# A change to a kernel

A Trainium2 kernel in raw Bass. Each change is traced through the code before it is run; then its result is given, and at the end why.

## The inputs

From the reference program:

~~~python
D_MODEL = 1024
BATCH = 1
SEQ = 128
DEPTH = 2
DEC_BATCH = 1
DEC_SEQ = 128
PAST_LEN = 128
GRID_W = 64
N_EVEN = (DEPTH + 1) // 2
N_ODD = DEPTH // 2
HEAD_DIM = 64
NAT_HEADS = 8
NAT_WIN_H = 8
NAT_WIN_W = 16
DIFF_HEADS = 4
NAT_WIDTH = NAT_HEADS * HEAD_DIM
DIFF_WIDTH = DIFF_HEADS * 2 * HEAD_DIM
EVEN_IN = 3 * NAT_WIDTH + 3 * DIFF_WIDTH
EVEN_OUT = NAT_WIDTH + DIFF_WIDTH
ROPE_THETA = 10000.0
Q_BLOCK = 128
DN_HEADS = 8
DN_DK = 128
DN_DV = 128
DN_QK_WIDTH = DN_HEADS * DN_DK
DN_WIDTH = DN_HEADS * DN_DV
DN_CONV_CH = 2 * DN_QK_WIDTH + DN_WIDTH
DN_CONV = 3
DN_CHUNK = 64
ODD_IN = DN_CONV_CH + 4 * DN_HEADS + DN_WIDTH
N_EXPERTS = 16
N_GROUPS = 4
EXPERTS_PER_GROUP = N_EXPERTS // N_GROUPS
TOP_K = 2
EXPERT_FF = 512
ALPHA = (2 * DEPTH) ** 0.25
BETA = (8 * DEPTH) ** -0.25
EPS = 1e-5
kernel_name = 'nat_diffattn_deltanet_moe_diffusion_step'
F32 = jnp.float32
~~~

The reference program's inputs, by name, type and shape:

~~~text
x_prompt: float32 [1, 128, 1024]
x_sample: float32 [1, 128, 1024]
cache_nat_k: float32 [1, 1, 128, 8, 64]
cache_nat_v: float32 [1, 1, 128, 8, 64]
cache_diff_k: float32 [1, 1, 128, 4, 2, 64]
cache_diff_v: float32 [1, 1, 128, 4, 128]
state_delta: float32 [1, 1, 2, 8, 128, 128]
c: float32 [1, 1024]
c_ctx: float32 [1024]
w_in_even: float32 [1, 1024, 3072]
w_out_even: float32 [1, 1024, 1024]
nat_bias: float32 [1, 8, 15, 31]
diff_lam: float32 [1, 4, 64]
diff_subln: float32 [1, 128]
w_in_odd: float32 [1, 1024, 4128]
conv_odd: float32 [1, 3, 3072]
a_log_odd: float32 [1, 2, 8]
dt_bias_odd: float32 [1, 2, 8]
onorm_odd: float32 [1, 128]
w_out_odd: float32 [1, 1024, 1024]
ada_w: float32 [2, 1024, 6144]
ada_b: float32 [2, 6144]
ln_g: float32 [2, 2, 1024]
ln_b: float32 [2, 2, 1024]
router_w: float32 [1024, 16]
router_b: float32 [16]
moe_wg: float32 [2, 16, 1024, 512]
moe_wu: float32 [2, 16, 1024, 512]
moe_wd: float32 [2, 16, 512, 1024]
~~~

## The kernel

This version passes the check below. Parts that the changes do not touch are left out, as marked.

~~~python
from contextlib import ExitStack
import math
import concourse.bass as bass
from concourse import mybir
P = 128
D = 1024
KC = D // P
T = 256
SLOT = 4096
RING = 6
DEPTH = 2
N_EXP = 16
FF = 512
FC = FF // P
HEADS = 8
# ... lines 16 to 23 left out
LEVELS = 7
BIG = 1e30
F32 = mybir.dt.float32
ALU = mybir.AluOpType
ACT = mybir.ActivationFunctionType
AX = mybir.AxisListType.X
# ... lines 30 to 36 stand in the diff
EVEN_W = {"rope_c": (0, 64), "rope_s": (64, 128), "window": (128, 256)}
PARAM_W = {}
_at = 0
for _n, _w in (("cond", KC * 2), ("ada_b", 192), ("ln_g", 4 * 16), ("ln_b", 4 * 16), ("router", KC * 16),
# ... lines 41 to 45 left out
def build_program(nc, slots, x_t, consts, even_consts, params, nat_kc, nat_vc, diff_kc, diff_vc, nat_bias, lam_in, state0,
                  y_out, nk_out, nv_out, dk_out, dv_out, st_out):
    ctx = ExitStack()
    with ctx:
# ... lines 50 to 53 left out
        act_t = sb("act_t", [P, KC, T])
# ... lines 55 to 58 left out
        arena = sb("arena", [P, 17408])
# ... lines 60 to 62 left out
        bank = [ctx.enter_context(nc.psum_tensor(f"bank{i}", [P, 512], F32)) for i in range(8)]
        def c_(name):
            a, b = CONST_W[name]
            return cst[:, a:b]
# ... lines 67 to 72 left out
        ident = c_("ident")
        sems = {}
        def S(name):
            if name not in sems:
                sems[name] = ctx.enter_context(nc.semaphore(name))
            return sems[name]
# ... lines 79 to 108 left out
        sp_x, sp_a, sp_b, g_tok, beta, nbeta, egc, kdec = (take(32) for _ in range(8))
# ... lines 110 to 114 left out
        o_d = sb("o_delta", [P, 2, 1024])
        ada_acc = o_d[:, :, :].rearrange("p b (s n) -> p b s n", s=2)
        a_at = [0]
        def ar(n, reset=False):
            if reset:
                a_at[0] = 0
            a_at[0] += n
            assert a_at[0] <= 17408, a_at[0]
            return arena[:, a_at[0] - n:a_at[0]]
# ... lines 124 to 138 left out
        xg = ar(5120, True).rearrange("p (c n) -> p c n", c=KC)
        ys = arena[:, 0:4096].rearrange("p (t n) -> p t n", t=4)
        yt = ar(5120).rearrange("p (c n) -> p c n", c=KC)
# ... lines 142 to 146 left out
        gate_t = ar(1024).rearrange("p (t n) -> p t n", t=4)
        sg = ar(1024).rearrange("p (b n) -> p b n", b=2)
        he = ar(1024).rearrange("p (b n) -> p b n", b=2)
        sg2, he2 = ar(512), ar(512)
        y_tok = arena[:, 0:2048].rearrange("p (s n) -> p s n", s=2)
        dqkv = ar(6144, True).rearrange("p (s n) -> p s n", s=2)
        dgate = ar(2048).rearrange("p (s n) -> p s n", s=2)
        qk_t = ar(4096).rearrange("p (w s h n) -> p w s h n", w=2, s=2, h=HEADS)
        work_at = a_at[0]
        zpad = ar(3 * 260).rearrange("p (b s n) -> p b s n", b=3, s=2)
        conv_o = ar(3 * 256).rearrange("p (b s n) -> p b s n", b=3, s=2)
# ... lines 158 to 175 stand in the diff
        class Chain:
            def __init__(self, eng, name):
                self.eng, self.sem, self.n = eng, S(name), 0
            def link(self, ins):
                ins.then_inc(self.sem, 1)
                self.n += 1
                self.eng.wait_ge(self.sem, self.n)
            def post(self, ins):
                ins.then_inc(self.sem, 1)
                self.n += 1
# ... lines 186 to 203 left out
        def ada_part(eng, ch, streams, job, chunks=range(KC)):
# ... lines 205 to 210 left out
            for c in chunks:
                for s in streams:
# ... lines 213 to 215 left out
                    elif eng is nc.gpsimd:
                        ch.link(eng.tensor_scalar(ada_prod[:, :], w[:, c, :], col, None, ALU.mult))
                        ins = eng.tensor_tensor(acc, acc, ada_prod[:, :], ALU.add)
                    else:
                        ins = eng.scalar_tensor_tensor(acc, w[:, c, :], col, acc, ALU.mult, ALU.add)
# ... lines 221 to 226 left out
            if 1 in streams and chunks[-1] == KC - 1:
                ada_wait(eng, job)
                eng.sem_inc(slot_free[k], 1)
        def ada_dve(dve, ch, job, chunks=range(KC)):
# ... lines 231 to 244 left out
        def ada_store(dve, job, bk):
            dve.wait_ge(S("ada_sums"), job + 1)
            sl = slice(8 * job, 8 * job + 8)
            dve.tensor_tensor(mod[:, sl], bk[:, 0:8], p_("ada_b")[:, sl], ALU.add).then_inc(S("ada_stored"), 1)
# ... lines 249 to 262 left out
        def ln_act(act, ch, site):
            act.wait_ge(S("ln_centred"), site + 1)
            act.activation(act_t[:, :, :], res[:, :, :], ACT.Square).then_inc(S("ln_sq"), 1)
# ... lines 266 to 268 left out
            act.activation(t, t, ACT.Exp, scale=-0.5).then_inc(S("ln_rstd"), 1)
        def ln_dve(dve, ch, site):
            dve.wait_ge(S("ln_mean"), site + 1)
            mean = bank[6][:, 0:T].unsqueeze(1).to_broadcast([P, KC, T])
            dve.tensor_tensor(res[:, :, :], res[:, :, :], mean, ALU.subtract).then_inc(S("ln_centred"), 1)
# ... lines 274 to 280 left out
            if site < 3:
# ... lines 282 to 287 left out
                dve.tensor_tensor(av, av, bcast(bm, P), ALU.add).then_inc(S("ln_h"), 1)
# ... lines 289 to 311 left out
        def transposes(pe, bk, srcs):
            for j, src in enumerate(srcs):
                last = pe.transpose(bk[:, j * P:(j + 1) * P], src, ident)
            return last
# ... lines 316 to 415 left out
        def moe_act(act, ch, layer, n0):
            L = layer
            act.wait_ge(S("logits"), L + 1)
            act.activation(scores, bank[0][:, 0:32], ACT.Exp, scale=-1.0).then_inc(S("sig_exp"), 1)
            for n in range(4):
                s, q = n // 2, n % 2
                act.wait_ge(S("htok_done"), 4 * L + n + 1)
                act.activation(h_tok[:, s, q * 512:(q + 1) * 512], bank[2 + n][:, :], ACT.Copy).then_inc(S("htok_copied"), 1)
            for c in range(KC):
                act.wait_ge(S("xg_done"), c + 1 + 8 * L)
                act.activation(xg[:, c, 0:512], bank[2 + c % 4][:, :], ACT.Copy).then_inc(S("xg_copied"), 1)
# ... lines 427 to 431 left out
            act.sem_inc(S("y_copied"), 4)
            def silu(i, n):
# ... lines 434 to 445 left out
                for m in range(2):
                    act.sem_inc(slot_free[at_ring(n0, 3 * n + m)[0]], 1)
            def y_copy(i, n):
# ... lines 449 to 455 left out
                act.sem_inc(slot_free[at_ring(n0, 3 * n + 2)[0]], 1)
# ... lines 457 to 469 left out
        def moe_dve(dve, ch, layer, n0):
# ... lines 471 to 515 left out
            dve.tensor_tensor(gates.rearrange("p (s e) -> p s e", s=2), r_a.rearrange("p (s e) -> p s e", s=2),
                              bcast(w2[:, 4:6], 16), ALU.mult).then_inc(S("gates_ready"), 1)
# ... lines 518 to 539 left out
                                      c_("tile4").unsqueeze(1).to_broadcast([P, 4, 4]), ALU.subtract))
# ... lines 541 to 552 left out
            def he_product(i, n):
# ... lines 554 to 558 left out
                second_round(dve, i, n, L, body, lambda: dve.sem_inc(S("round2"), N_R2))
# ... lines 560 to 576 left out
        def out_pe(pe, layer, n0):
            for q in range(2):
                k = wait_slot(pe, n0, q)
                w = ring[:, k, :].rearrange("p (c n) -> p c n", c=KC)
                for b in range(2):
                    for o in range(2):
                        m = 2 * b + o
                        for c in range(KC):
                            last = pe.matmul(bank[2 * q + b][:, o * T:(o + 1) * T], w[:, c, m * P:(m + 1) * P],
                                             act_t[:, c, :], start=(c == 0), stop=(c == KC - 1))
                    last.then_inc(S("mix_done"), 1)
        def out_dve(dve, ch, layer, n0):
            for q in range(2):
                for b in range(2):
                    dve.wait_ge(S("mix_done"), 4 * layer + 2 * q + b + 1)
                    for o in range(2):
                        for s in range(2):
                            c = 4 * q + 2 * b + o
                            r = res[:, c, s * P:(s + 1) * P]
                            last = dve.scalar_tensor_tensor(r, bank[2 * q + b][:, o * T + s * P:o * T + (s + 1) * P],
# ... lines 597 to 605 stand in the diff
                if i >= 2:
                    pe.wait_ge(S("tok_copied"), i - 1)
                for s in range(2):
                    last = pe.transpose(bank[4 + i % 2][:, s * P:(s + 1) * P], conv_o[:, i % 3, s, :], ident)
                last.then_inc(S("tok_done"), 1)
            for i in range(24):
# ... lines 612 to 615 left out
                for c in range(KC):
                    last = pe.matmul(bank[i % 3][:, 0:T], w[:, c, (i % 4) * P:(i % 4 + 1) * P], act_t[:, c, :],
# ... lines 618 to 635 left out
            for s in range(2):
                for c in range(KC):
                    last = pe.matmul(bank[6][:, s * 32:s * 32 + 32], act_t[:, c, s * P:(s + 1) * P],
                                     p_("w_ab")[:, c * 32:c * 32 + 32], start=(c == 0), stop=(c == KC - 1))
            last.then_inc(S("ab_done"), 1)
            ada_sum(pe, N_ADA - 1, bank[5])
            pe.wait_ge(S("g_ready"), 1)
            gv = g_tok.rearrange("p (s d h) -> p s d h", s=2, d=2)
            for i, (m, d) in enumerate((("le", 0), ("ge", 1), ("gt", 0), ("lt", 1))):
                last = pe.matmul(bank[7][:, i * 16:i * 16 + 16], c_(m), gv[:, :, d, :], start=True, stop=True)
# ... lines 646 to 648 left out
            for n in range(8):
                w, s, hq = n // 4, (n // 2) % 2, n % 2
                if n >= 4:
                    pe.wait_ge(S("qkt_copied"), n - 3)
                for j in range(4):
                    h = 4 * hq + j
                    last = pe.transpose(bank[n % 4][:, j * P:(j + 1) * P],
                                        dqkv[:, s, w * 1024 + h * P:w * 1024 + (h + 1) * P], ident)
# ... lines 657 to 750 stand in the diff
                for q in range(2):
                    for j in range(4):
                        c = 4 * q + j
                        last = pe.transpose(bank[2 * s + q][:, j * P:(j + 1) * P],
                                            o_d[:, s, c * P:(c + 1) * P], ident)
# ... lines 756 to 759 left out
        def delta_act(act, ch):
            ab = ab_raw.rearrange("p (s n) -> p s n", s=2)
            for i in range(24):
# ... lines 763 to 767 left out
                act.activation(zpad[:, i % 3, :, 1:129], bank[i % 3][:, 0:T].rearrange("p (s n) -> p s n", s=2),
                               ACT.Copy).then_inc(S("z_copied"), 1)
                if i % 4 == 3:
                    act.sem_inc(slot_free[at_ring(OIN0, 2 * (i // 4))[0]], 1)
# ... lines 772 to 776 left out
            for q in range(2):
# ... lines 778 to 781 left out
                act.sem_inc(slot_free[at_ring(OIN0, 2 * (6 + q))[0]], 1)
            act.wait_ge(S("sp_abs"), 1)
            ch.link(act.activation(sp_b, sp_b, ACT.Exp, scale=-1.0))
            act.activation(sp_b, sp_b, ACT.Ln, bias=1.0).then_inc(S("sp_ln"), 1)
            act.activation(beta.rearrange("p (s n) -> p s n", s=2), ab[:, :, 16:32], ACT.Exp, scale=-1.0)\
               .then_inc(S("beta_exp"), 1)
            act.activation(negA, p_("a_log"), ACT.Exp).then_inc(S("a_exp"), 1)
            act.wait_ge(S("qk_ss"), 1)
            ch.link(act.activation(qk_ss, qk_ss, ACT.Ln))
            act.activation(qk_ss, qk_ss, ACT.Exp, scale=-0.5).then_inc(S("qk_rs"), 1)
            act.wait_ge(S("gsum_done"), 1)
            gs = bank[7][:, 0:64].rearrange("p (i s h) -> p i s h", i=4, s=2)
            ev, kv = (x.rearrange("p (s d h) -> p s d h", s=2, d=2) for x in (egc, kdec))
            for i, (dst, d) in enumerate(((ev, 0), (ev, 1), (kv, 0), (kv, 1))):
                last = act.activation(dst[:, :, d, :], gs[:, i], ACT.Exp)
            last.then_inc(S("gsum_copied"), 1)
            act.wait_ge(S("gsum_copied"), 1)
            for n in range(8):
                w, s, hq = n // 4, (n // 2) % 2, n % 2
# ... lines 801 to 834 stand in the diff
            for s in range(2):
                for q in range(2):
                    act.wait_ge(S("dot_done"), 2 * s + q + 1)
                    act.activation(act_t[:, 4 * q:4 * q + 4, s * P:(s + 1) * P],
                                   bank[2 * s + q][:, :].rearrange("p (h n) -> p h n", h=4), ACT.Copy,
                                   scale=p_("onorm")).then_inc(S("dot_copied"), 1)
            act.wait_ge(S("dot_copied"), 4)
# ... lines 842 to 900 stand in the diff
            ab = ab_raw.rearrange("p (s n) -> p s n", s=2)
            cw = p_("conv").rearrange("p (i j) -> p i j", j=3)
            def to_tok(i):
                dve.wait_ge(S("tok_done"), i + 1)
                dve.tensor_copy(dqkv[:, :, i * P:(i + 1) * P], bank[4 + i % 2][:, 0:T].rearrange("p (s n) -> p s n", s=2))\
# ... lines 906 to 925 left out
            dve.wait_ge(S("ab_done"), 1)
# ... lines 927 to 936 left out
            dve.tensor_tensor(g_tok.rearrange("p (s n) -> p s n", s=2), sp_a.rearrange("p (s n) -> p s n", s=2),
                              negA.unsqueeze(1).to_broadcast([P, 2, 16]), ALU.mult).then_inc(S("g_ready"), 1)
            ch.link(dve.tensor_scalar(beta, beta, 1.0, None, ALU.add))
            ch.link(dve.reciprocal(beta, beta))
            ch.link(dve.tensor_scalar(nbeta, beta, -1.0, None, ALU.mult))
            ada_store(dve, N_ADA - 1, bank[5])
            dve.wait_ge(S("tok_copied"), 24)
            for s in range(2):
                qk = dqkv[:, s, 0:2048]
# ... lines 946 to 949 left out
            rv = qk_ss.rearrange("p (s w h) -> p s w h", s=2, w=2)
            ch.link(dve.tensor_scalar(rv[:, :, 0, :], rv[:, :, 0, :], float(P) ** -0.5, None, ALU.mult))
            for s in range(2):
# ... lines 953 to 1017 stand in the diff
                ch.link(dve.tensor_tensor(dsq[:, s * 1024:(s + 1) * 1024], o_d[:, s, :], o_d[:, s, :], ALU.mult))
            ch.link(dve.tensor_reduce(o_ss, dsq.rearrange("p (h n) -> p h n", h=16), AX, ALU.add))
            dve.tensor_scalar(o_ss, o_ss, 1.0 / P, EPS, ALU.mult, ALU.add).then_inc(S("o_ss"), 1)
            dve.wait_ge(S("o_rs"), 1)
            for s in range(2):
                oo = o_d[:, s, :].rearrange("p (h n) -> p h n", h=8)
                ch.link(dve.tensor_tensor(oo, oo, bcast(o_ss[:, s * 8:s * 8 + 8], P), ALU.mult))
                dve.tensor_tensor(o_d[:, s, :], o_d[:, s, :], dgate[:, s, :], ALU.mult).then_inc(S("do_ready"), 1)
# ... lines 1026 to 1028 left out
        def _(pe):
# ... lines 1030 to 1060 left out
            def sc(p):
# ... lines 1062 to 1064 left out
                for j in range(2):
                    bk = bank[p % 2 + 6 * j]
# ... lines 1067 to 1147 left out
        def _(act):
# ... lines 1149 to 1152 left out
            act.activation(res[:, :, :], act_t[:, :, :], ACT.Copy, scale=ALPHA).then_inc(S("alpha_x"), 1)
            meet(act, "act")
            act.activation(lam_w[:, 0:2], lam_w[:, 0:2], ACT.Exp).then_inc(S("lam_exp"), 1)
            for n in range(12):
# ... lines 1157 to 1165 left out
                act.sem_inc(S("proj_copied"), 1)
                if s == 1:
                    act.sem_inc(slot_free[at_ring(EIN0, 2 * q)[0]], 1)
                if s == 0 and q in (1, 2, 4, 5):
                    act.sem_inc(S("kv_out_ready"), 1)
# ... lines 1171 to 1205 left out
            act.activation(rms[:, 0:8], rms[:, 0:8], ACT.Exp, scale=-0.5).then_inc(S("o_rms"), 1)
# ... lines 1207 to 1210 left out
            for g in range(2):
                act.wait_ge(S("ot_done"), g + 3)
                act.activation(act_t[:, 4:8, g * P:(g + 1) * P], bank[2 + g][:, :].rearrange("p (c n) -> p c n", c=4),
                               ACT.Copy, scale=sub_g).then_inc(S("ot_copied"), 1)
# ... lines 1215 to 1229 left out
            for g in range(4):
                s, q = g // 2, g % 2
                act.wait_ge(S("yt_done"), g + 1)
                act.activation(y_tok[:, s, q * 512:(q + 1) * 512], bank[g][:, :], ACT.Copy).then_inc(S("y_ready"), 1)
        @block.vector
        def _(dve):
# ... lines 1236 to 1260 left out
            for q in range(6):
# ... lines 1262 to 1283 left out
                dve.sem_inc(S("proj_copied"), 1)
                dve.sem_inc(slot_free[at_ring(EIN0, 2 * q)[0]], 1)
# ... lines 1286 to 1296 left out
            for p in range(17):
# ... lines 1298 to 1312 left out
                if kind == 0:
                    dve.tensor_tensor(pb[:, :, 0:nk], pb[:, :, 0:nk], bcast(rs, nk), ALU.mult).then_inc(S("p_ready"), 1)
# ... lines 1315 to 1330 left out
            dve.sem_inc(S("o_normed"), 1)
# ... lines 1332 to 1351 left out
        def _(sp):
# ... lines 1353 to 1362 left out
        def _(pool):
            ch = Chain(pool, "pool_step")
            pool.dma_start(act_t[:, :, :], x_t).then_inc(S("x_in"), 16)
# ... lines 1366 to 1396 left out
def shape_constants():
    import numpy as np
    f = np.float32
# ... lines 1400 to 1412 stand in the diff
    out["rope_c"] = np.concatenate([np.cos(ar), np.cos(ar), np.cos(ac), np.cos(ac)], 1)
    out["rope_s"] = np.concatenate([-np.sin(ar), np.sin(ar), -np.sin(ac), np.sin(ac)], 1)
    start = np.clip(i % 64 - 8, 0, 48)[:, None]
    ok = ((c % 64) >= start) & ((c % 64) < start + 16)
    out["window"] = np.where(ok, 0.0, -BIG)
    out["iota"] = np.broadcast_to(i.astype(f), (P, P))
    out["tile4"] = np.broadcast_to(128.0 * np.arange(4), (P, 4))
    out["rank4"] = np.broadcast_to(4.0 - np.arange(4), (P, 4))
    out["rank16"] = np.broadcast_to(16.0 - np.arange(16), (P, 16))
    return [np.ascontiguousarray(np.concatenate([np.asarray(out[n], f) for n in names], 1)) for names in (CONST_W, EVEN_W)]
def kernel(**inputs):
    import numpy as np
    import concourse.bacc as bacc
    from concourse.bass_utils import run_bass_kernel_spmd as run
    a = {k: np.asarray(v) for k, v in inputs.items()}
# ... lines 1428 to 1491 left out
~~~

## The check

Each version is built for the chip and then run in the instruction-level simulator with its race detector on. The run must end, and the outputs must be finite and agree with the reference within bounds. A version can fail by a data race, a semaphore race, a deadlock, NaN or inf, wrong values, a read of memory that it has not written, or a refusal by the build. The simulator fills memory that was never written with NaN and refuses most reads of bytes that still belong to an earlier tile.

## Change 1, to the kernel above

~~~diff
--- before.py
+++ after.py
@@ -30,7 +30,7 @@
 CONST_W = {}
 _at = 0
 for _n, _w in (("ident", 128), ("mean", 128), ("le", 128), ("gt", 128), ("ge", 128), ("lt", 128),
-               ("level", 2 * LEVELS * 128), ("iota", 128), ("tile4", 4), ("rank4", 4), ("rank16", 16)):
+               ("level", LEVELS * 128), ("half", LEVELS * 128), ("iota", 128), ("tile4", 4), ("rank4", 4), ("rank16", 16)):
     CONST_W[_n] = (_at, _at + _w)
     _at += _w
 N_CONST = _at
@@ -158,18 +158,13 @@
         a_at[0] = work_at
         dsq = ar(2048)
         a_at[0] = work_at
-        sets = []
-        for _ in range(2):
-            sets.append({n: None for n in ("X", "XT", "LT", "LM", "Y", "AT", "DT")})
-        for n in ("X", "XT", "LT", "LM", "Y"):
-            for w in sets:
-                w[n] = ar(512).rearrange("p (h n) -> p h n", h=4)
-        free_q = [dqkv[:, 0, 0:1024], dqkv[:, 1, 0:1024]]
-        for w, f in zip(sets, free_q):
-            w["AT"] = f[:, 0:512].rearrange("p (h n) -> p h n", h=4)
-            w["DT"] = f[:, 512:1024].rearrange("p (h n) -> p h n", h=4)
+        sets = [{n: ar(512).rearrange("p (h n) -> p h n", h=4) for n in ("X", "XT", "LT", "LM", "Y")} for _ in range(2)]
+        for w, f in zip(sets, (dqkv[:, 0, 0:1024], dqkv[:, 1, 0:1024])):
+            w["AT"] = f.rearrange("p (d h n) -> p d h n", d=2, h=4)
         st_stage = dqkv[:, 1, 1024:2048].rearrange("p (b h n) -> p b h n", b=2, h=4)
-        s0 = act_t[:, :, :].rearrange("p c n -> p (c n)").rearrange("p (d h n) -> p d h n", d=2, h=HEADS)
+        act_flat = act_t[:, :, :].rearrange("p c n -> p (c n)")
+        s0 = act_flat.rearrange("p (d h n) -> p d h n", d=2, h=HEADS)
+        decay = [f.rearrange("p (u d h n) -> p u d h n", u=2, d=2, h=4) for f in (act_flat, dqkv[:, 0, 1024:3072])]
         def bcast(ap, n):
             return ap.unsqueeze(2).to_broadcast([ap.shape[0], ap.shape[1], n])
         block = ctx.enter_context(nc.Block())
@@ -597,9 +592,18 @@
                                                             gate_col(layer, 2, c, s), r, ALU.mult, ALU.add)
                 dve.sem_inc(slot_free[at_ring(n0, q)[0]], 1)
             ch.link(last)
-        BATCHES = [(s, d, hq) for s in range(2) for hq in range(2) for d in range(2)]
-        def lev(b2, lv, u):
-            return b2 * 2 * (LEVELS - 1) + 2 * (lv - 1) + u + 1
+        DIRS = (("le", "gt"), ("ge", "lt"))
+        def lev(s, lv, u):
+            return s * 2 * (LEVELS - 1) + 2 * (lv - 1) + u + 1
+        def heads4(ap):
+            return ap.rearrange("p (h n) -> p h n", h=4)
+        def mask4(ap):
+            return ap.unsqueeze(1).to_broadcast([P, 4, P])
+        def level_mask(name, lv):
+            return mask4(c_(name)[:, lv * P:(lv + 1) * P])
+        def per_head(x, s, d, u):
+            i = (s * 2 + d) * 8 + 4 * u
+            return bcast(x[:, i:i + 4], P)
         def delta_pe(pe):
             def tr(i):
                 pe.wait_ge(S("conv_done"), i + 1)
@@ -657,94 +661,87 @@
                 last.then_inc(S("qkt_done"), 1)
             pe.wait_ge(S("qkt_copied"), 8)
             pe.wait_ge(S("gsum_copied"), 1)
-            for b2 in range(4):
-                for u in range(2):
-                    b = 2 * b2 + u
-                    s, d, hq = BATCHES[b]
+            for s in range(2):
+                for u in range(2):
+                    i = 2 * s + u
                     w = sets[u]
-                    pe.wait_ge(S("gm_ready"), b + 1)
-                    if b >= 2:
-                        pe.wait_ge(S("batch_end"), b - 1)
-                    pe.matmul(bank[3 * u][:, :], c_("gt") if d == 0 else c_("lt"),
-                              w["LM"].rearrange("p h n -> p (h n)"), start=True, stop=True).then_inc(S("diff_done"), 1)
+                    if s == 1:
+                        pe.wait_ge(S("set_end"), u + 1)
+                    for d, name in enumerate(("LM", "Y")):
+                        pe.wait_ge(S("gm_ready"), 2 * i + d + 1)
+                        pe.matmul(bank[4 * u + d][:, :], c_(DIRS[d][1]), w[name].rearrange("p h n -> p (h n)"),
+                                  start=True, stop=True).then_inc(S("diff_done"), 1)
                     for j in range(4):
-                        kt = qk_t[:, 1, s, 4 * hq + j, :]
-                        pe.matmul(bank[3 * u + 1][:, j * P:(j + 1) * P], kt, kt, start=True, stop=True)
-                        last = pe.matmul(bank[3 * u + 2][:, j * P:(j + 1) * P], kt, qk_t[:, 0, s, 4 * hq + j, :],
+                        kt = qk_t[:, 1, s, 4 * u + j, :]
+                        pe.matmul(bank[4 * u + 2][:, j * P:(j + 1) * P], kt, kt, start=True, stop=True)
+                        last = pe.matmul(bank[4 * u + 3][:, j * P:(j + 1) * P], kt, qk_t[:, 0, s, 4 * u + j, :],
                                          start=True, stop=True)
                     last.then_inc(S("kk_done"), 1)
                 for u in range(2):
-                    b = 2 * b2 + u
-                    w = sets[u]
-                    pe.wait_ge(S("xt0_ready"), b + 1)
-                    for j in range(4):
-                        last = pe.transpose(bank[3 * u][:, j * P:(j + 1) * P], w["XT"][:, j, :], ident)
-                    last.then_inc(S("x0_done"), 1)
+                    pe.wait_ge(S("xt0_ready"), 2 * s + u + 1)
+                    transposes(pe, bank[4 * u], [sets[u]["XT"][:, j, :] for j in range(4)]).then_inc(S("x0_done"), 1)
                 for lv in range(1, LEVELS):
                     for u in range(2):
                         w = sets[u]
-                        pe.wait_ge(S("lm_ready"), lev(b2, lv, u))
-                        if lv == 1:
-                            pe.wait_ge(S("x0_copied"), 2 * b2 + u + 1)
-                        else:
-                            pe.wait_ge(S("x_summed"), lev(b2, lv - 1, u))
+                        pe.wait_ge(S("lm_ready"), lev(s, lv, u))
+                        pe.wait_ge(S("xm_ready"), lev(s, lv, u))
                         for j in range(4):
-                            last = pe.matmul(bank[3 * u][:, j * P:(j + 1) * P], w["LM"][:, j, :], w["X"][:, j, :],
+                            last = pe.matmul(bank[4 * u][:, j * P:(j + 1) * P], w["LM"][:, j, :], decay[s][:, u, 0, j, :],
                                              start=True, stop=True)
                         last.then_inc(S("ly_done"), 1)
                     for u in range(2):
                         w = sets[u]
-                        pe.wait_ge(S("ly_copied"), lev(b2, lv, u))
-                        if lv == 1:
-                            pe.wait_ge(S("at_ready"), 2 * b2 + u + 1)
+                        pe.wait_ge(S("ly_copied"), lev(s, lv, u))
+                        pe.wait_ge(S("xtm_ready"), lev(s, lv, u))
                         for j in range(4):
-                            last = pe.matmul(bank[3 * u + 1][:, j * P:(j + 1) * P], w["Y"][:, j, :], w["XT"][:, j, :],
+                            xtm = decay[s][:, u, 1, j, :]
+                            if lv < LEVELS - 1:
+                                pe.matmul(bank[4 * u + 2][:, j * P:(j + 1) * P], xtm, w["Y"][:, j, :], start=True, stop=True)
+                            last = pe.matmul(bank[4 * u + 1][:, j * P:(j + 1) * P], w["Y"][:, j, :], xtm,
                                              start=True, stop=True)
-                        if lv < LEVELS - 1:
-                            for j in range(4):
-                                last = pe.matmul(bank[3 * u + 2][:, j * P:(j + 1) * P], w["XT"][:, j, :], w["Y"][:, j, :],
-                                                 start=True, stop=True)
                         last.then_inc(S("dx_done"), 1)
-                for u in range(2):
-                    b = 2 * b2 + u
-                    s, d, hq = BATCHES[b]
+                if s == 1:
+                    pe.wait_ge(S("s0_in"), 16)
+                    for u in range(2):
+                        pe.wait_ge(S("x_summed"), lev(s, LEVELS - 1, u))
+                        for w_, bk in ((1, 0), (0, 2)):
+                            for d in range(2):
+                                for j in range(4):
+                                    last = pe.matmul(bank[4 * u + bk + d][:, j * P:(j + 1) * P],
+                                                     qk_t[:, w_, s, 4 * u + j, :], s0[:, d, 4 * u + j, :],
+                                                     start=True, stop=True)
+                            last.then_inc(S("ks_done"), 1)
+                for u in range(2):
+                    i = 2 * s + u
                     w = sets[u]
+                    pe.wait_ge(S("xt_forward"), i + 1)
+                    pe.wait_ge(S("xt_backward"), i + 1)
                     if s == 1:
-                        pe.wait_ge(S("s0_in"), 16)
-                        pe.wait_ge(S("x_summed"), lev(b2, LEVELS - 2, u))
+                        pe.wait_ge(S("rhs_ready"), u + 1)
+                    for d, name in enumerate(("LM", "LT")):
                         for j in range(4):
-                            h = 4 * hq + j
-                            pe.matmul(bank[3 * u][:, j * P:(j + 1) * P], qk_t[:, 1, s, h, :], s0[:, d, h, :],
-                                      start=True, stop=True)
-                            last = pe.matmul(bank[3 * u + 2][:, j * P:(j + 1) * P], qk_t[:, 0, s, h, :], s0[:, d, h, :],
+                            h = 4 * u + j
+                            r = w[name][:, j, :] if s == 1 else dqkv[:, s, 2048 + h * P:2048 + (h + 1) * P]
+                            last = pe.matmul(bank[4 * u + d][:, j * P:(j + 1) * P], decay[s][:, u, d, j, :], r,
                                              start=True, stop=True)
-                        last.then_inc(S("ks_done"), 1)
-                for u in range(2):
-                    b = 2 * b2 + u
-                    s, d, hq = BATCHES[b]
+                    last.then_inc(S("vn_done"), 1)
+                for u in range(2):
+                    i = 2 * s + u
                     w = sets[u]
-                    pe.wait_ge(S("xt_final"), b + 1)
+                    pe.wait_ge(S("vn_ready"), i + 1)
                     for j in range(4):
-                        h = 4 * hq + j
-                        r = w["Y"][:, j, :] if s == 1 else dqkv[:, s, 2048 + h * P:2048 + (h + 1) * P]
-                        last = pe.matmul(bank[3 * u + 1][:, j * P:(j + 1) * P], w["XT"][:, j, :], r, start=True, stop=True)
-                    last.then_inc(S("vn_done"), 1)
-                for u in range(2):
-                    b = 2 * b2 + u
-                    s, d, hq = BATCHES[b]
-                    w = sets[u]
-                    pe.wait_ge(S("vn_ready"), b + 1)
-                    for j in range(4):
-                        last = pe.matmul(bank[3 * u][:, j * P:(j + 1) * P], w["AT"][:, j, :], w["X"][:, j, :],
-                                         start=True, stop=True)
+                        for d, name in enumerate(("X", "Y")):
+                            last = pe.matmul(bank[4 * u + 2][:, j * P:(j + 1) * P], w["AT"][:, d, j, :], w[name][:, j, :],
+                                             start=(d == 0), stop=(d == 1))
                     last.then_inc(S("o_done"), 1)
                     if s == 0:
-                        pe.wait_ge(S("kd_ready"), b + 1)
-                        for j in range(4):
-                            h = 4 * hq + j
-                            last = pe.matmul(bank[3 * u + 1][:, j * P:(j + 1) * P],
-                                             dqkv[:, s, 1024 + h * P:1024 + (h + 1) * P], w["LM"][:, j, :],
-                                             start=True, stop=True)
+                        pe.wait_ge(S("kd_ready"), u + 1)
+                        for d, name in enumerate(("LM", "LT")):
+                            for j in range(4):
+                                h = 4 * u + j
+                                last = pe.matmul(bank[4 * u + 3 * d][:, j * P:(j + 1) * P],
+                                                 dqkv[:, s, 1024 + h * P:1024 + (h + 1) * P], w[name][:, j, :],
+                                                 start=True, stop=True)
                         last.then_inc(S("st_done"), 1)
             for s in range(2):
                 pe.wait_ge(S("do_ready"), s + 1)
@@ -801,34 +798,26 @@
                 act.wait_ge(S("qkt_done"), n + 1)
                 act.activation(qk_t[:, w, s, 4 * hq:4 * hq + 4, :], bank[n % 4][:, :].rearrange("p (h n) -> p h n", h=4),
                                ACT.Copy).then_inc(S("qkt_copied"), 1)
-            for b2 in range(4):
-                for u in range(2):
-                    b = 2 * b2 + u
-                    w = sets[u]
-                    act.wait_ge(S("diff_done"), b + 1)
-                    act.activation(w["DT"], bank[3 * u][:, :].rearrange("p (h n) -> p h n", h=4), ACT.Exp)\
-                       .then_inc(S("dt_ready"), 1)
-                for u in range(2):
-                    b = 2 * b2 + u
-                    w = sets[u]
-                    act.wait_ge(S("x0_done"), b + 1)
-                    act.activation(w["X"], bank[3 * u][:, :].rearrange("p (h n) -> p h n", h=4), ACT.Copy)\
-                       .then_inc(S("x0_copied"), 1)
+            for s in range(2):
+                for u in range(2):
+                    for d in range(2):
+                        act.wait_ge(S("diff_done"), 4 * s + 2 * u + d + 1)
+                        act.activation(decay[s][:, u, d], heads4(bank[4 * u + d][:, :]), ACT.Exp).then_inc(S("dt_ready"), 1)
+                for u in range(2):
+                    act.wait_ge(S("x0_done"), 2 * s + u + 1)
+                    act.activation(sets[u]["X"], heads4(bank[4 * u][:, :]), ACT.Copy).then_inc(S("x0_copied"), 1)
                 for lv in range(1, LEVELS):
                     for u in range(2):
-                        w = sets[u]
-                        act.wait_ge(S("ly_done"), lev(b2, lv, u))
-                        act.activation(w["Y"], bank[3 * u][:, :].rearrange("p (h n) -> p h n", h=4), ACT.Copy)\
-                           .then_inc(S("ly_copied"), 1)
-                for u in range(2):
-                    b = 2 * b2 + u
-                    s, d, hq = BATCHES[b]
-                    if s == 0:
-                        act.wait_ge(S("st_done"), b + 1)
-                        if b >= 2:
-                            act.wait_ge(S(f"state_out{u}"), 16)
-                        act.activation(st_stage[:, u], bank[3 * u + 1][:, :].rearrange("p (h n) -> p h n", h=4), ACT.Copy)\
-                           .then_inc(S("st_ready"), 1)
+                        act.wait_ge(S("ly_done"), lev(s, lv, u))
+                        act.activation(sets[u]["Y"], heads4(bank[4 * u][:, :]), ACT.Copy).then_inc(S("ly_copied"), 1)
+                if s == 0:
+                    for u in range(2):
+                        act.wait_ge(S("st_done"), u + 1)
+                        for d in range(2):
+                            if u == 1:
+                                act.wait_ge(S(f"state_out{d}"), 16)
+                            act.activation(st_stage[:, d], heads4(bank[4 * u + 3 * d][:, :]), ACT.Copy)\
+                               .then_inc(S("st_ready"), 1)
             act.wait_ge(S("o_ss"), 1)
             ch.link(act.activation(o_ss, o_ss, ACT.Ln))
             act.activation(o_ss, o_ss, ACT.Exp, scale=-0.5).then_inc(S("o_rs"), 1)
@@ -842,59 +831,58 @@
             act.sem_inc(S("dot_banks_free"), 1)
         def delta_pool(pool, ch):
             pool.memset(zpad, 0.0).then_inc(S("pad_zero"), 1)
-            pool.wait_ge(S("ab_done"), 1)
-            pool.dma_start(s0, state0).then_inc(S("s0_in"), 16)
-            pool.wait_ge(S("qkt_done"), 8)
-            lvl = c_("level").rearrange("p (d l n) -> p d l n", d=2, l=LEVELS)
-            def mask4(ap):
-                return ap.unsqueeze(1).to_broadcast([P, 4, P])
-            def gcol(x, s, d, hq):
-                i = (s * 2 + d) * 8 + 4 * hq
-                return bcast(x[:, i:i + 4], P)
-            def st_out_dma(b):
-                s, d, hq = BATCHES[b]
-                pool.wait_ge(S("st_ready"), b + 1)
-                pool.dma_start(st_out[d, :, 4 * hq:4 * hq + 4, :], st_stage[:, b % 2]).then_inc(S(f"state_out{b % 2}"), 16)
-            for b2 in range(4):
-                for u in range(2):
-                    b = 2 * b2 + u
-                    s, d, hq = BATCHES[b]
+            for s in range(2):
+                for u in range(2):
                     w = sets[u]
-                    if b >= 2:
-                        pool.wait_ge(S("batch_end"), b - 1)
-                    pool.tensor_tensor(w["LM"], mask4(c_("le") if d == 0 else c_("ge")), gcol(g_tok, s, d, hq), ALU.mult)\
-                        .then_inc(S("gm_ready"), 1)
-                for u in range(2):
-                    b = 2 * b2 + u
-                    s, d, hq = BATCHES[b]
+                    if s == 1:
+                        pool.wait_ge(S("set_end"), u + 1)
+                    elif u == 0:
+                        pool.wait_ge(S("g_ready"), 1)
+                    for d, name in enumerate(("LM", "Y")):
+                        pool.tensor_tensor(w[name], mask4(c_(DIRS[d][0])), per_head(g_tok, s, d, u), ALU.mult)\
+                            .then_inc(S("gm_ready"), 1)
+                for u in range(2):
+                    for d in range(2):
+                        pool.wait_ge(S("dt_ready"), 4 * s + 2 * u + d + 1)
+                        pool.tensor_tensor(decay[s][:, u, d], decay[s][:, u, d], mask4(c_(DIRS[d][0])), ALU.mult)\
+                            .then_inc(S("dtm_ready"), 1)
+                for u in range(2):
                     w = sets[u]
-                    pool.wait_ge(S("dt_ready"), b + 1)
-                    pool.tensor_tensor(w["LT"], w["DT"], gcol(nbeta, s, d, hq), ALU.mult).then_inc(S("dtb_ready"), 1)
-                    pool.tensor_tensor(w["DT"], w["DT"], mask4(c_("le") if d == 0 else c_("ge")), ALU.mult)\
-                        .then_inc(S("dtm_ready"), 1)
-                for lv in range(LEVELS):
+                    pool.wait_ge(S("lt_ready"), 2 * s + u + 1)
+                    ch.link(pool.tensor_tensor(w["XT"], w["LT"], level_mask("level", 0), ALU.mult))
+                    pool.tensor_tensor(w["XT"], w["XT"], mask4(ident), ALU.add).then_inc(S("xt0_ready"), 1)
+                for lv in range(1, LEVELS):
                     for u in range(2):
-                        b = 2 * b2 + u
-                        s, d, hq = BATCHES[b]
                         w = sets[u]
-                        if lv == 0:
-                            pool.wait_ge(S("lt_ready"), b + 1)
-                            ch.link(pool.tensor_tensor(w["XT"], w["LT"], mask4(lvl[:, d, 0]), ALU.mult))
-                            pool.tensor_tensor(w["XT"], w["XT"], mask4(ident), ALU.add).then_inc(S("xt0_ready"), 1)
+                        if lv >= 2:
+                            pool.wait_ge(S("ly_done"), lev(s, lv - 1, u))
+                        pool.tensor_tensor(w["LM"], w["LT"], level_mask("level", lv), ALU.mult).then_inc(S("lm_ready"), 1)
+                    for u in range(2):
+                        w = sets[u]
+                        if lv == 1:
+                            pool.wait_ge(S("xt0_ready"), 2 * s + u + 1)
+                            pool.wait_ge(S("at_ready"), 2 * s + u + 1)
                         else:
-                            if lv >= 2:
-                                pool.wait_ge(S("ly_done"), lev(b2, lv - 1, u))
-                            pool.tensor_tensor(w["LM"], w["LT"], mask4(lvl[:, d, lv]), ALU.mult).then_inc(S("lm_ready"), 1)
-                for u in range(2):
-                    b = 2 * b2 + u
-                    s, d, hq = BATCHES[b]
-                    w = sets[u]
-                    if s == 0:
-                        pool.wait_ge(S("vn_ready"), b + 1)
-                        pool.tensor_tensor(w["LM"], w["X"], gcol(kdec, s, d, hq), ALU.mult).then_inc(S("kd_ready"), 1)
-                if b2 < 2:
+                            pool.wait_ge(S("x_summed"), lev(s, lv - 1, u))
+                        pool.tensor_tensor(decay[s][:, u, 1], w["XT"], level_mask("half", lv), ALU.mult)\
+                            .then_inc(S("xtm_ready"), 1)
+                for u in range(2):
+                    pool.wait_ge(S("x_summed"), lev(s, LEVELS - 1, u))
+                    pool.tensor_tensor(decay[s][:, u, 1], sets[u]["XT"], mask4(c_(DIRS[1][0])), ALU.mult)\
+                        .then_inc(S("xt_backward"), 1)
+                if s == 0:
+                    pool.wait_ge(S("vn_done"), 2)
+                    pool.dma_start(s0, state0).then_inc(S("s0_in"), 16)
                     for u in range(2):
-                        st_out_dma(2 * b2 + u)
+                        w = sets[u]
+                        pool.wait_ge(S("vn_ready"), u + 1)
+                        ch.link(pool.tensor_tensor(w["LM"], w["X"], per_head(kdec, s, 0, u), ALU.mult))
+                        pool.tensor_tensor(w["LT"], w["Y"], per_head(kdec, s, 1, u), ALU.mult).then_inc(S("kd_ready"), 1)
+                    for u in range(2):
+                        for d in range(2):
+                            pool.wait_ge(S("st_ready"), 2 * u + d + 1)
+                            pool.dma_start(st_out[d, :, 4 * u:4 * u + 4, :], st_stage[:, d])\
+                                .then_inc(S(f"state_out{d}"), 16)
             pool.wait_ge(S("state_out0"), 32)
             pool.wait_ge(S("state_out1"), 32)
         def delta_dve(dve, ch):
@@ -953,65 +941,69 @@
                 qk = dqkv[:, s, 0:2048].rearrange("p (h n) -> p h n", h=16)
                 last = dve.tensor_tensor(qk, qk, bcast(qk_ss[:, s * 16:s * 16 + 16], P), ALU.mult)
             last.then_inc(S("qk_ready"), 1)
-            def b4(x, s, d, hq):
-                i = (s * 2 + d) * 8 + 4 * hq
-                return bcast(x[:, i:i + 4], P)
             def ps(i):
-                return bank[i][:, :].rearrange("p (h n) -> p h n", h=4)
-            for b2 in range(4):
-                for u in range(2):
-                    b = 2 * b2 + u
+                return heads4(bank[i][:, :])
+            for s in range(2):
+                for u in range(2):
+                    i = 2 * s + u
                     w = sets[u]
-                    dve.wait_ge(S("kk_done"), b + 1)
-                    dve.wait_ge(S("dtb_ready"), b + 1)
-                    dve.tensor_tensor(w["LT"], w["LT"], ps(3 * u + 1), ALU.mult).then_inc(S("lt_ready"), 1)
-                    dve.wait_ge(S("dtm_ready"), b + 1)
-                    dve.tensor_tensor(w["AT"], w["DT"], ps(3 * u + 2), ALU.mult).then_inc(S("at_ready"), 1)
-                for u in range(2):
-                    dve.wait_ge(S("x0_copied"), 2 * b2 + u + 1)
+                    dve.wait_ge(S("kk_done"), i + 1)
+                    dve.wait_ge(S("dtm_ready"), 2 * i + 2)
+                    ch.post(dve.tensor_tensor(w["X"], decay[s][:, u, 0], per_head(nbeta, s, 0, u), ALU.mult))
+                    ch.link(dve.tensor_tensor(w["XT"], decay[s][:, u, 1], per_head(nbeta, s, 1, u), ALU.mult))
+                    ch.link(dve.tensor_tensor(w["X"], w["X"], w["XT"], ALU.add))
+                    dve.tensor_tensor(w["LT"], w["X"], ps(4 * u + 2), ALU.mult).then_inc(S("lt_ready"), 1)
+                for u in range(2):
+                    w = sets[u]
+                    ch.link(dve.tensor_tensor(w["AT"][:, 0], decay[s][:, u, 0], ps(4 * u + 3), ALU.mult))
+                    dve.tensor_tensor(w["AT"][:, 1], decay[s][:, u, 1], ps(4 * u + 3), ALU.mult).then_inc(S("at_ready"), 1)
+                for u in range(2):
+                    dve.wait_ge(S("x0_copied"), 2 * s + u + 1)
+                    dve.tensor_tensor(decay[s][:, u, 0], sets[u]["X"], level_mask("half", 1), ALU.mult)\
+                        .then_inc(S("xm_ready"), 1)
                 for lv in range(1, LEVELS):
                     for u in range(2):
                         w = sets[u]
-                        dve.wait_ge(S("dx_done"), lev(b2, lv, u))
+                        dve.wait_ge(S("dx_done"), lev(s, lv, u))
                         if lv < LEVELS - 1:
-                            ch.link(dve.tensor_tensor(w["X"], w["X"], ps(3 * u + 2), ALU.add))
-                        dve.tensor_tensor(w["XT"], w["XT"], ps(3 * u + 1), ALU.add).then_inc(S("x_summed"), 1)
-                        dve.wait_ge(S("x_summed"), lev(b2, lv, u))
-                for u in range(2):
-                    b = 2 * b2 + u
-                    s, d, hq = BATCHES[b]
+                            ch.link(dve.tensor_tensor(w["X"], w["X"], ps(4 * u + 2), ALU.add))
+                            dve.tensor_tensor(decay[s][:, u, 0], w["X"], level_mask("half", lv + 1), ALU.mult)\
+                                .then_inc(S("xm_ready"), 1)
+                        dve.tensor_tensor(w["XT"], w["XT"], ps(4 * u + 1), ALU.add).then_inc(S("x_summed"), 1)
+                for u in range(2):
+                    dve.wait_ge(S("x_summed"), lev(s, LEVELS - 1, u))
+                    dve.tensor_tensor(decay[s][:, u, 0], sets[u]["XT"], mask4(c_(DIRS[0][0])), ALU.mult)\
+                        .then_inc(S("xt_forward"), 1)
+                if s == 1:
+                    for u in range(2):
+                        w = sets[u]
+                        v = heads4(dqkv[:, s, 2048 + 512 * u:2048 + 512 * u + 512])
+                        dve.wait_ge(S("ks_done"), 2 * u + 1)
+                        ch.post(dve.tensor_tensor(w["LM"], ps(4 * u), per_head(egc, s, 0, u), ALU.mult))
+                        ch.link(dve.tensor_tensor(w["LT"], ps(4 * u + 1), per_head(egc, s, 1, u), ALU.mult))
+                        ch.link(dve.tensor_tensor(w["LM"], v, w["LM"], ALU.subtract))
+                        dve.tensor_tensor(w["LT"], v, w["LT"], ALU.subtract).then_inc(S("rhs_ready"), 1)
+                    for u in range(2):
+                        w = sets[u]
+                        oo = heads4(o_d[:, s, 512 * u:512 * u + 512])
+                        dve.wait_ge(S("ks_done"), 2 * u + 2)
+                        ch.post(dve.tensor_tensor(oo, ps(4 * u + 2), per_head(egc, s, 0, u), ALU.mult))
+                        ch.link(dve.tensor_tensor(w["Y"], ps(4 * u + 3), per_head(egc, s, 1, u), ALU.mult))
+                        ch.link(dve.tensor_tensor(oo, oo, w["Y"], ALU.add))
+                for u in range(2):
                     w = sets[u]
-                    if s == 1:
-                        dve.wait_ge(S("ks_done"), b - 3)
-                        ch.link(dve.tensor_tensor(w["Y"], ps(3 * u), b4(egc, s, d, hq), ALU.mult))
-                        vv = dqkv[:, s, 2048 + 512 * hq:2048 + 512 * hq + 512].rearrange("p (h n) -> p h n", h=4)
-                        ch.link(dve.tensor_tensor(w["Y"], vv, w["Y"], ALU.subtract))
-                        oo = o_d[:, s, 512 * hq:512 * hq + 512].rearrange("p (h n) -> p h n", h=4)
-                        ch.link(dve.tensor_tensor(w["LT"], ps(3 * u + 2), b4(egc, s, d, hq), ALU.mult))
-                        if d == 0:
-                            ch.link(dve.tensor_copy(oo, w["LT"]))
-                        else:
-                            ch.link(dve.tensor_tensor(oo, oo, w["LT"], ALU.add))
-                    dve.sem_inc(S("xt_final"), 1)
-                for u in range(2):
-                    b = 2 * b2 + u
-                    s, d, hq = BATCHES[b]
-                    w = sets[u]
-                    dve.wait_ge(S("vn_done"), b + 1)
-                    dve.tensor_tensor(w["X"], ps(3 * u + 1), b4(beta, s, d, hq), ALU.mult).then_inc(S("vn_ready"), 1)
-                for u in range(2):
-                    b = 2 * b2 + u
-                    s, d, hq = BATCHES[b]
-                    w = sets[u]
-                    dve.wait_ge(S("o_done"), b + 1)
-                    oo = o_d[:, s, 512 * hq:512 * hq + 512].rearrange("p (h n) -> p h n", h=4)
-                    if s == 0 and d == 0:
-                        ch.link(dve.tensor_copy(oo, ps(3 * u)))
+                    dve.wait_ge(S("vn_done"), 2 * s + u + 1)
+                    ch.link(dve.tensor_tensor(w["X"], ps(4 * u), per_head(beta, s, 0, u), ALU.mult))
+                    dve.tensor_tensor(w["Y"], ps(4 * u + 1), per_head(beta, s, 1, u), ALU.mult).then_inc(S("vn_ready"), 1)
+                for u in range(2):
+                    oo = heads4(o_d[:, s, 512 * u:512 * u + 512])
+                    dve.wait_ge(S("o_done"), 2 * s + u + 1)
+                    if s == 0:
+                        ch.link(dve.tensor_copy(oo, ps(4 * u + 2)))
+                        dve.wait_ge(S("st_ready"), 2 * u + 2)
+                        dve.sem_inc(S("set_end"), 1)
                     else:
-                        ch.link(dve.tensor_tensor(oo, oo, ps(3 * u), ALU.add))
-                    if s == 0:
-                        dve.wait_ge(S("st_ready"), b + 1)
-                    dve.sem_inc(S("batch_end"), 1)
+                        ch.link(dve.tensor_tensor(oo, oo, ps(4 * u + 2), ALU.add))
             dve.wait_ge(S("ada_stored"), N_ADA)
             fold_norm(dve, ch, 2, 1, 3)
             for s in range(2):
@@ -1400,13 +1392,9 @@
     i = np.arange(P)
     r, c = i[:, None], i[None, :]
     out = {"ident": r == c, "mean": np.full((P, P), 1.0 / D), "le": r <= c, "gt": r > c, "ge": r >= c, "lt": r < c}
-    lv = []
-    for d in range(2):
-        for k in range(LEVELS):
-            same = (r >> (k + 1)) == (c >> (k + 1))
-            hi_r, hi_c = ((r >> k) & 1) == 1, ((c >> k) & 1) == 1
-            lv.append(same & ((~hi_r & hi_c) if d == 0 else (hi_r & ~hi_c)))
-    out["level"] = np.concatenate(lv, 1)
+    out["level"] = np.concatenate([((r >> (k + 1)) == (c >> (k + 1))) & ((r >> k) % 2 != (c >> k) % 2)
+                                   for k in range(LEVELS)], 1)
+    out["half"] = np.concatenate([np.where((r >> k) % 2 == 0, r >= c, r <= c) for k in range(LEVELS)], 1)
     inv = (f(10000.0) ** (-np.arange(16, dtype=f) / f(16))).astype(f)
     ar = (i // 64).astype(f)[:, None] * inv
     ac = (i % 64).astype(f)[:, None] * inv
~~~

### Trace

1. Hunks in order.
   - CONST_W: "level" is halved and "half" is added.
   - Scratch: `sets` is laid out set by set, AT holds two directions, and `decay[0]` takes act_t while `decay[1]` takes `dqkv[:, 0, 1024:3072]`. DT is gone.
   - Helpers: DIRS, a new `lev`, heads4, mask4, level_mask, per_head.
   - `delta_pe`: two trips over s, both directions together, banks 4u..4u+3; new xm_ready, xtm_ready, xt_forward, xt_backward, rhs_ready, set_end.
   - `delta_act`: writes decay, X, Y, st_stage.
   - `delta_pool`: `ab_done` and `qkt_done` waits are replaced by `g_ready`, and the state0 DMA moves.
   - `delta_dve`: rewritten the same way.
   - `shape_constants`: symmetric level masks and half masks.

2. Constants. Old level: 2·7·128 = 1792 columns. New: 896 + 896 = 1792. Each list concatenates seven [128,128] blocks, so widths agree.

3. Arena space. dqkv 6144 + dgate 2048 + qk_t 4096 = 12288, which is work_at. Ten tiles of 512 add 5120, giving 17408, exactly the asserted limit. The build accepts it.

4. Offsets relative to work_at. The new comprehension runs names inside a set: set 0 has X 0–512, XT 512–1024, LT 1024–1536, LM 1536–2048, Y 2048–2560; set 1 starts at 2560, with LM 4096–4608 and Y 4608–5120. The old loops ran sets inside names, so LM of set 0 began at 3072. Aliases at the same base: zpad 0–780, conv_o 780–1548, and `dsq = ar(2048)` at 0–2048. LM of set 0 now lies wholly inside dsq and over the last 12 columns of conv_o. The overlap matters only if the waits allow it; step 10 takes it up.

5. Does decay[0] overwrite act_t too early? ACT writes it after `diff_done`, on a PE matmul after the w_ab products reading act_t; matmuls complete in program order. The later load `pool.dma_start(s0, state0)` follows `pool.wait_ge(S("vn_done"), 2)`, and those vn matmuls are the last readers of decay[0]. Closed.

6. Does decay[1] destroy k or v of stream 0? It is written for s=1 after `diff_done` 5. ACT has already passed `st_done` 2, and PE has finished both vn and st products of s=0. For st_stage, the k of stream 1 is not read again in token layout, since st runs only for s=0. Both hold.

7. PSUM banks.
   - Bank 7 held gsum, and PE waits `gsum_copied`.
   - Bank 5 held the last ada sum and bank 6 the ab product. PE waits `qkt_copied` 8; the link from qk_ready to the qkt transposes is in left-out lines, and the bank 6 reader is left out too.
   - Level 1: ly reuses bank 4u after xm_ready, hence after x0_copied. dx writes 4u+2 after lt_ready led to lm_ready.
   - The o group alternates start and accumulate per j; j=0 is complete before j=1's start clears the bank's bits.
   - st uses 4u and 4u+3, already read for vn_ready and at_ready.
   No conflict appears in the printed lines.

8. Semaphore counts. `lev(0,1,0)` = 1, `lev(0,6,1)` = 12, `lev(1,1,0)` = 13. xm_ready gets 2 before the levels and 2 in each of levels 1–5: 12 per s. xtm_ready gets 12 and x_summed 12. dt_ready reaches 8; `dtm_ready` 2i+2 ends at 8. set_end reaches 2 with waits of 1 and 2. state_out0 and state_out1 reach 32. Could the st staging hang? ACT for u=1 waits state_out{d} ≥ 16, and Pool issues that DMA after st_ready 1 and 2; DVE waits st_ready 2 then 4. No cycle.

9. Level loop and s=1 tail. XT is read by Pool for xtm before dx, and DVE adds into XT only after `dx_done`. DVE rewrites decay[.,0] after the ly matmul reading it. rhs into LM and LT follows the last level's readers through x_summed. Pool touches no PSUM. These hold.

10. The removed Pool waits. Before, Pool passed `pool.wait_ge(S("qkt_done"), 8)` before its first write to LM. Now trip s=0, u=0 has only `pool.wait_ge(S("g_ready"), 1)`, followed by `pool.tensor_tensor(w[name], mask4(c_(DIRS[d][0])), per_head(g_tok, s, d, u), ALU.mult)` with name "LM": work columns 1536–2048. What does DVE still do after raising g_ready? In order: three small ops on beta, `ada_store`, `dve.wait_ge(S("tok_copied"), 24)`, then for each s `qk = dqkv[:, s, 0:2048]` and its sum of squares into qk_ss. Squaring 2048 columns at once for a grouped reduction takes a 2048-column scratch.

11. Is that scratch dsq? Lines 946–949 are left out, so the name is not printed there. dsq is exactly 2048 wide, and the printed o norm follows the same pattern: `dsq[:, s * 1024:(s + 1) * 1024]`, then `tensor_reduce(o_ss, dsq...)`. That makes it probable, not certain. If so, the qk squaring writes columns 0–2048 on DVE while Pool writes 1536–2048. DVE's next printed wait on Pool is dtm_ready, long afterwards; PE's wait on gm_ready protects the PE read alone. The Trainium skill's architecture page describes engines as parallel processors, ordered only through semaphores. Nothing printed orders this write pair.

12. Consequence. PE reads LM only after `qkt_copied` 8, hence after the qk norm by the expected chain. DVE squares may replace the g mask there, corrupting the first decay; or Pool's mask may enter the k sums of heads 4–7 (columns 1536–2048 of qk). Either would give wrong values, but the unordered accesses exist on every schedule and come first. The conv_o tail may also be exposed; its reader's order before g_ready is in left-out lines.

13. Weighing. Space, banks, counts and the new alias buffers hold in the printed lines. The one serious fault is LM of set 0, moved into dsq's range at the moment Pool's start moved ahead of the qk norm. The expected report is an unordered Pool write against DVE accesses in the arena, with wrong values as its shadow. The remaining doubt is the unprinted name of the squaring scratch.

Verdict before the run: it fails with a data race (chance of passing: 17 in 100).

### Result

The version failed with a data race.

~~~text
RaceCondition: Single-core race (core 0)
WRITE(arena) without proper synchronization with prior op WRITE(arena) which is Pool instruction #126, but this WRITE is only synchronized with Pool instructions through #125.
Prior Instruction I-8666 :  PL TensorTensor wait:S[g_ready]>=1 out=[dt.float32@arena_set+13824:[[17408, 128], [1, 512]]] in=[dt.float32@cst_set+256:[[2712, 128], [0, 4], [1, 128]], dt.float32@small_set+345:[[680, 128], [1, 4], [0, 128]]] op=AluOpType.mult  update:S[gm_ready]++1
Current Instruction I-7757 : DVE TensorTensor wait:S[tok_copied]>=24 out=[dt.float32@arena_set+12288:[[17408, 128], [1, 2048]]] in=[dt.float32@arena_set:[[17408, 128], [1, 2048]], dt.float32@arena_set:[[17408, 128], [1, 2048]]] op=AluOpType.mult  update:S[dve_step]++1
~~~

## Trying a fix

Steps 10 and 11 found it. The prior write is Pool's `gm_ready` product: set 0's LM at arena 13824 = 12288 + 1536, behind `g_ready` alone. The current DVE write covers 2048 columns from 12288 after `tok_copied` 24, dsq's range exactly. Pool needs a wait that follows the squares: `qk_ready`.

~~~diff
--- before.py
+++ after.py
@@ -839,4 +839,5 @@
                     elif u == 0:
                         pool.wait_ge(S("g_ready"), 1)
+                        pool.wait_ge(S("qk_ready"), 1)
                     for d, name in enumerate(("LM", "Y")):
                         pool.tensor_tensor(w[name], mask4(c_(DIRS[d][0])), per_head(g_tok, s, d, u), ALU.mult)\
~~~

DVE raises `qk_ready` after scaling q and k by values derived from the squares, so both its writes and its reads of the scratch come before Pool's first mask. That point also follows `tok_copied` 24, which covers the tail of conv_o. The semaphore has one printed increment and DVE needs nothing from this Pool loop to reach it, so no deadlock is expected. A second fault in the rewritten level loop, or in left-out lines, remains possible. Chance of passing: 85 in 100.

The patched version passed the check.

The run confirms that ordering Pool after `qk_ready` removes the race and exposes no second fault in the simulator; the patched version was not run on a chip. The patch cures the fault but gives up the overlap of Pool's first masks with the qk norm, set 1's masks included, though those lie past dsq. Placing set 0's LM beyond dsq's 2048 columns would also separate the writes. That `qk_ready` follows the reads of the squares rests on left-out lines.

## Why change 1 failed

Before the change, `pool.wait_ge(S("qkt_done"), 8)` held Pool until after the qk norm, by a link from `qk_ready` to the qkt transposes that stands in left-out lines, and LM of set 0 lay outside dsq. Either protection alone kept these writes apart; the change removed both.

The rule comes from the architecture page of the Trainium skill: engines run in parallel and only semaphores order them. On a chip the squares can replace the mask before PE, held by qkt_copied 8, reads it (not run).

The trace in hindsight. The trace's forecast was right, by the right cause. Steps 10 and 11 decided it: the removed qkt_done wait, then LM inside dsq's range. The offsets of step 4, the total of 17408 in step 3 and the counts of step 8 hold when recounted.

Step 11 rested on left-out lines when it guessed that the squares land in dsq; the message confirms the place, if not the name. Step 12's conv_o doubt stays unsettled for the failing version. In the patched version Pool's first mask follows tok_copied 24 through qk_ready, so it comes after the transposes that read conv_o. The unprinted links in step 7 stay unprinted.

To carry over. When a change moves aliased scratch tiles or lets an engine start on an earlier semaphore, recompute the offset of each tile affected and compare it with every alias that another engine may still use once the writer's waits have passed. Where they overlap, look for a semaphore that orders the two.
